# A change to a kernel

A Trainium2 kernel in raw Bass. Each change is traced through the code before it is run; then its result is given, and at the end why.

## The inputs

From the reference program:

~~~python
D_MODEL = 2048
BATCH = 1
SEQ = 256
DEPTH = 1
N_HEADS = 16
QK_NOPE_DIM = 128
QK_ROPE_DIM = 64
QK_HEAD_DIM = QK_NOPE_DIM + QK_ROPE_DIM
V_HEAD_DIM = 128
Q_LORA_RANK = 512
KV_LORA_RANK = 512
ROPE_THETA = 10000.0
Q_BLOCK = 128
POOL_WINDOWS = (2, 4, 8, 16)
POOL_GROUPS = 4
POOL_GROUP_DIM = D_MODEL // 8
POOL_WIDTH = POOL_GROUPS * POOL_GROUP_DIM
N_BRANCHES = 2
D_FF = (8 * D_MODEL + 3 * 256 - 1) // (3 * 256) * 256
EPS = 1e-6
IN_SPLITS = (Q_LORA_RANK, KV_LORA_RANK, QK_ROPE_DIM, POOL_WIDTH, N_BRANCHES * D_MODEL)
D_IN = sum(IN_SPLITS)
CHUNK = 64
SB_HEADS = 8
SB_HEAD_DIM = 128
SB_WIDTH = SB_HEADS * SB_HEAD_DIM
SGU_GROUPS = 8
SGU_GROUP_DIM = 128
SGU_WIDTH = SGU_GROUPS * SGU_GROUP_DIM
SGU_LEN = 128
D_FF_2 = 4 * D_MODEL
IN_COLS = 3 * SB_WIDTH + 2 * SGU_WIDTH + 2 * D_MODEL
_drawn_inputs = setup_inputs
def setup_inputs(seed=0):
    out = dict(first_inputs(seed))
    for name, value in second_inputs(seed + 1).items():
        if name != "x":
            out[name + "_2"] = value
    return out
def setup_inputs(seed=0):
    import zlib
    import numpy as np
    out = dict(_drawn_inputs(seed))
    spreads = {}
    factors = {'attn_norm_g': 4.413,
     'b_gate': 8.0,
     'q_a_norm_g': 8.0,
     'kv_a_norm_g': 8.0,
     'q_norm_g': 8.0,
     'k_norm_g': 8.0,
     'pool_scale': 14.532,
     'ffn_norm_g': 12.816,
     'g_q_2': 200.0,
     'g_k_2': 200.0,
     'sgu_ln_g_2': 38.384,
     'sgu_ln_b_2': 200.0,
     'b_spatial_2': 31.616,
     'g_mix_2': 5.24,
     'g_ff_2': 8.0}
    for name, (base, spread) in spreads.items():
        noise = np.random.default_rng([zlib.crc32(name.encode()), seed]).standard_normal(out[name].shape)
        drawn = base * np.exp(spread * noise) if base else spread * noise
        out[name] = __import__('jax').numpy.asarray(drawn.astype(out[name].dtype))
    for name, factor in factors.items():
        out[name] = (out[name] * factor).astype(out[name].dtype)
    return out
~~~

## The kernel

This version passes the check below. Parts that the changes do not touch are left out, as marked.

~~~python
# ... lines 1 to 3 stand in the diff
F32 = mybir.dt.float32
F32R = mybir.dt.float32r
I32 = mybir.dt.int32
ALU = mybir.AluOpType
ACT = mybir.ActivationFunctionType
AX = mybir.AxisListType
P = 128
TOK = 2
S = TOK * P
D = 2048
KC = D // P
N = 512
# ... lines 16 to 38 left out
RAW = 4
SPLIT = 4
# ... lines 41 to 43 left out
NB1 = D_FF // N
# ... lines 45 to 54 stand in the diff
TAIL = [(0, 3 * N, 4 * N), (1, 3 * N, 3 * N + 256), (1, 3 * N + 256, 4 * N)]
T_QK, T_WS, T_US, T_FF2 = NB1, NB1 + 4, NB1 + 5, 7
COPIES1 = 4 * (TURNS1 - 1) + 1
# ... lines 58 to 90 left out
class At:
    def __init__(self, name, i=0):
        gran = panel = 0
        for stage, turns, panels in PLAN:
            sizes = [k // 2 for k, _ in panels]
            if stage == name:
                break
            gran += turns * sum(sizes)
            panel += turns * len(panels)
        self.i, self.panels = i, panels
        self.gran0, self.panel0 = gran, panel
        self.starts = [sum(sizes[:p]) for p in range(len(sizes) + 1)]
        self.per = self.starts[-1]
        assert turns == 1 or self.per % (2 * RAW) == 0
    def gran(self, p, k=0):
        return self.i * self.per + (self.gran0 + self.starts[p] + k)
    def slot(self, p, k=0):
        return (self.gran0 + self.starts[p] + k) % SPLIT
    def raw_slot(self, p, k=0):
        return (self.gran0 + self.starts[p] + k) // 2 % RAW
    def loads(self, p, k=0):
        gran = self.gran0 + self.starts[p] + k
        return self.i * (16 * self.per // (2 * RAW)) + 16 * (gran // (2 * RAW) + (gran < KR_END))
    def end(self, p):
        return self.gran(p, self.panels[p][0] // 2)
    def panel(self, p):
        return self.i * len(self.panels) + (self.panel0 + p)
    def pair(self, p):
        return (self.panel0 + p) % 2
def two_blocks(nc, x, positions, attn_norm_g, w_in, b_gate, q_a_norm_g, w_q_b, kv_a_norm_g, w_kv_b,
# ... lines 121 to 125 left out
    def place(name, shape, dtype=F32, offset=None):
        size = 4 * int(np.prod(shape[1:]))
        if offset is None:
            offset = at_byte[0]
            at_byte[0] += (size + 31) // 32 * 32
        return nc.alloc_sbuf_tensor_at(name, shape, dtype, offset=offset)
    xres = place("xres", [P, TOK, D])
    lhs_hi = place("lhs_hi", [P, KC, S], F32R)
    lhs_lo = place("lhs_lo", [P, KC, S], F32R)
    raw = place("raw", [P, RAW, 4, N])
    w_hi = place("w_hi", [P, SPLIT, 2, N], F32R)
    w_lo = place("w_lo", [P, SPLIT, 2, N], F32R)
# ... lines 138 to 140 left out
    act_at = at_byte[0]
    act_t = place("act_t", [P, KC, S])
    low_at = at_byte[0]
# ... lines 144 to 161 left out
    x_pairs = place("x_pairs", [P, 4, 2, S], F32, mix_at + 4 * 6144)
    t_hi = place("t_hi", [P, 4, N], F32R, mix_at + 4 * 4096)
# ... lines 164 to 170 stand in the diff
    one_lo = place("one_lo", [P, 4, P], F32R, k_rope_at)
# ... lines 172 to 283 left out
    hi_ready = sem("hi_ready")
    lo_ready = sem("lo_ready")
# ... lines 286 to 305 left out
    lhs_hi_ready = sem("lhs_hi_ready")
    lhs_ready = sem("lhs_ready")
# ... lines 308 to 358 left out
    s_sums_ready = sem("s_sums_ready")
    s_hi_ready = sem("s_hi_ready")
    s_ready = sem("s_ready")
    t_sum_ready = sem("t_sum_ready")
    t_hi_ready = sem("t_hi_ready")
    t_lo_ready = sem("t_lo_ready")
    t_used = sem("t_used")
# ... lines 366 to 393 left out
    def unit(u):
# ... lines 395 to 410 stand in the diff
        return ap.rearrange("(t p) n -> p t n", p=P)
    block = nc.Block()
    with block:
        @block.sync
        def _(sp):
            def load(at, p, w, col, row0=0, groups=None, skipped=0):
                kch, n = at.panels[p]
                for g in range(kch // 4) if groups is None else groups:
                    k = 2 * g
                    sp.wait_ge(lo_ready, at.gran(p, k) + 2 - skipped)
                    rows = w[bass.ds(row0 + g * 4 * P, 4 * P), bass.ds(col, n)]
                    sp.dma_start(raw[:, at.raw_slot(p, k), :, 0:n],
                                 rows.rearrange("(c p) n -> p c n", p=P)
                                 ).then_inc(raw_loaded[at.raw_slot(p, k)], 16)
# ... lines 425 to 434 left out
            for b in range(4):
# ... lines 436 to 441 left out
                if b < 2:
                    rows = w1[b * 4 * P:(b + 1) * 4 * P, COL_POOL:COL_POOL + N].rearrange("(c p) n -> p c n", p=P)
                    sp.dma_start(raw[:, b, 0:2, :], rows[:, 0:2]).then_inc(raw_first[b], 16)
                    sp.dma_start(raw[:, b, 2:4, :], rows[:, 2:4]).then_inc(raw_loaded[b], 16)
# ... lines 446 to 580 left out
            last = At("ffn2_last")
# ... lines 582 to 590 left out
        def _(pool):
# ... lines 592 to 701 left out
            def add_part(j, i):
                pool.wait_ge(sums_copied, i * 3 + (COPIES1 + j + 1))
                pool.sem_inc(moving, 1)
                pool.dma_start(xres[:, :, j * N:(j + 1) * N], gates, accum_op=ALU.add).then_inc(parts_added, 16)
# ... lines 706 to 718 left out
        def _(act):
            def hi(at, p, k0, k1, after_panel=None):
                for k in range(k0, k1):
                    width = at.panels[p][1] if after_panel is None else after_panel
                    act.wait_ge(raw_loaded[at.raw_slot(p, k)], at.loads(p, k))
                    act.wait_ge(gran_used, at.gran(p, k) + 1)
                    h = (at.gran0 + at.starts[p] + k) % 2
                    nc.scalar.activation(w_hi[:, at.slot(p, k), :, 0:width],
                                         raw[:, at.raw_slot(p, k), 2 * h:2 * h + 2, 0:width],
                                         ACT.Copy).then_inc(hi_ready, 1)
# ... lines 729 to 742 left out
            def x_norm(n_roots):
                root(n_roots, x_inv, x_inv)
# ... lines 745 to 747 left out
            def first_half(b):
                act.wait_ge(raw_first[b], 16)
                act.wait_ge(gran_used, at.gran(0, 2 * b) + 1)
                nc.scalar.activation(w_hi[:, at.slot(0, 2 * b), :, :], raw[:, b, 0:2, :],
                                     ACT.Copy).then_inc(hi_ready, 1)
            def scaled_pieces(kq):
                for p in (2 * kq, 2 * kq + 1):
                    t = p % 2
                    act.wait_ge(scaled, p + 1)
                    nc.scalar.activation(lhs_hi[:, 4 * kq:4 * kq + 4, t * P:(t + 1) * P],
                                         mix[:, t, kq * N:(kq + 1) * N].rearrange("p (c t) -> p c t", c=4),
                                         ACT.Copy).then_inc(lhs_hi_ready, 1)
            def moved_block(n, kq, free):
                act.wait_ge(row_moved[n % 2], pool_moves(n))
                if HALVED[n]:
# ... lines 763 to 769 stand in the diff
            def bridge(r, at, p, nxt, between=None):
                n = 4 * (r - 1)
                for kq in range(2):
                    hi(at, p, 4 + 2 * kq, 6 + 2 * kq)
                    moved_block(n + kq, kq, at.gran(p, 2 * kq + 2) + SPLIT)
# ... lines 775 to 813 left out
            def hi_kr(k0, k1):
                act.wait_ge(kr_loaded, 16)
                for k in range(k0, k1):
                    act.wait_ge(gran_used, at.gran(KR, k) + 1)
                    nc.scalar.activation(w_hi[:, at.slot(KR, k), :, 0:P], kr_raw[:, 2 * k:2 * k + 2, :],
                                         ACT.Copy).then_inc(hi_ready, 1)
# ... lines 820 to 842 left out
            nxt = At("pool")
# ... lines 844 to 965 left out
            at, nxt = At("out"), At("ffn_first")
# ... lines 967 to 973 left out
            def hid_turn(b, c0=0, first=0, split=False, dst=low_hi):
                if split:
                    act.wait_ge(last_moved_pool, 128)
                    act.wait_ge(last_moved_sp, 128)
                else:
                    act.wait_ge(moved, (b + first) * 256 + 256)
                nc.scalar.activation(hid_rows(dst, c0), turn_out.rearrange("p a n i -> p n a i"),
                                     ACT.Copy).then_inc(hid_hi_ready, 1)
# ... lines 982 to 987 left out
            def hi_ordinary(at, u, i):
                p, k = unit(u)
                if i is not None:
                    act.wait_ge(up_loaded[at.raw_slot(p, k)], up_loads(i, u))
                hi(at, p, k, k + 2)
            def hi_seven(at, u, i):
                p, k = unit(u)
                r = at.raw_slot(p, k)
                act.wait_ge(raw_loaded[r], at.loads(p, k))
                if i is not None:
                    act.wait_ge(up_loaded[r], up_loads(i, u))
# ... lines 999 to 1010 stand in the diff
                if j >= 2:
                    act.wait_ge(sums_added[j - 2], i * 16 + 16)
# ... lines 1013 to 1025 stand in the diff
                nc.scalar.activation(first_product, aux[:, 0, :], ACT.Copy).then_inc(product_copied, 1)
# ... lines 1027 to 1029 left out
                    nc.scalar.activation(act_f[:, t, :], gates[:, t, :], ACT.Sigmoid, scale=x_inv[:, t:t + 1])
# ... lines 1031 to 1037 stand in the diff
                copy_sums(at, 1, i, first)
                nxt = At("ffn", i + 1)
                hi_ordinary(nxt, 0, i + 1)
                copy_sums(at, 2, i)
                hi_seven(nxt, 1, i + 1)
# ... lines 1043 to 1051 left out
            hi(at, 1, 4, 6)
# ... lines 1053 to 1058 stand in the diff
            block(At("ffn", 0), 0, True)
# ... lines 1060 to 1066 stand in the diff
            hi(at, 6, 0, 2)
            hid_turn(NB1 - 1, 4, split=True)
# ... lines 1069 to 1095 left out
            def qk_moved(b):
                act.wait_ge(moved, 256 * (T_QK + b))
                nc.scalar.activation(hid_rows(qk_t, 4 * b), turn_out.rearrange("p a n i -> p n a i"),
                                     ACT.Copy).then_inc(moved_taken, 1)
# ... lines 1100 to 1102 left out
            for p in range(1, 10):
# ... lines 1104 to 1117 left out
                elif p <= 8:
# ... lines 1119 to 1123 left out
                    if p == 6:
                        act.wait_ge(moved, 256 * (T_WS))
                        nc.scalar.activation(ws_t.rearrange("p g (a i) -> p g a i", a=4),
                                             turn_out.rearrange("p a n i -> p n a i"),
                                             ACT.Copy).then_inc(moved_taken, 1)
# ... lines 1129 to 1150 left out
            def head2(at, p, head, last=False):
# ... lines 1152 to 1161 left out
                nc.scalar.activation(z_hi[:], z_pos, ACT.Copy).then_inc(z_hi_ready, 1)
# ... lines 1163 to 1166 left out
                if last:
                    for kq in range(2):
                        act.wait_ge(gran_used, at.gran(p, 2 * kq + 2) + SPLIT)
# ... lines 1170 to 1173 left out
                if last:
                    act.wait_ge(gran_used, at.gran(p, 6) + SPLIT)
# ... lines 1176 to 1196 left out
            at, nxt = At("out2"), At("ffn2_first")
# ... lines 1198 to 1204 left out
            at, first = At("ffn2_first"), At("ffn2", 0)
            hi(at, 1, 0, 3)
            x_norm(18)
            hi(at, 1, 3, 4)
# ... lines 1209 to 1221 stand in the diff
                for t in range(TOK):
# ... lines 1223 to 1226 left out
            def copy_part(at, j, i):
                panel_done(at, 2 + j)
                if j == 0:
                    act.wait_ge(flipped, i * 2 + (NB1 + T_FF2 + 3))
# ... lines 1231 to 1251 stand in the diff
                hi(at, 2, 2, 4)
                act.wait_ge(gates_ready, n + 1)
                relu_squares(gates)
                hi(at, 3, 0, 1)
# ... lines 1256 to 1263 stand in the diff
                    hid_turn(b + 2, 0, T_FF2 - 1, dst=last_hi)
                copy_part(at, 1, i)
                hi(at, 5, 0, 4)
                if last:
                    copy_part(at, 2, i)
                    hi(at, 6, 0, 2)
                    hid_turn(b + 3, 4, T_FF2 - 1, dst=last_hi)
# ... lines 1271 to 1282 stand in the diff
            block2(at, TURNS2 - 1, True)
# ... lines 1284 to 1286 left out
        def _(dve):
            v = nc.vector
            def lo(at, p, k0, k1, width=None):
                for k in range(k0, k1):
                    n = at.panels[p][1] if width is None else width
                    h = (at.gran0 + at.starts[p] + k) % 2
                    dve.wait_ge(hi_ready, at.gran(p, k) + 1)
                    v.tensor_tensor(w_lo[:, at.slot(p, k), :, 0:n],
                                    raw[:, at.raw_slot(p, k), 2 * h:2 * h + 2, 0:n],
                                    w_hi[:, at.slot(p, k), :, 0:n].bitcast(F32),
                                    ALU.subtract).then_inc(lo_ready, 1)
            def panel_done(at, p):
                dve.wait_ge(gran_used, at.end(p) + SPLIT)
            def inverse_root(n_roots, dst, src, count, between=None):
                v.tensor_scalar(dst, src, 1.0 / count, EPS, ALU.mult, ALU.add).then_inc(ms_ready, 1)
# ... lines 1302 to 1306 left out
            def x_norm(n_sums, n_roots, between=None):
                dve.wait_ge(sumsq, n_sums + 1)
                v.tensor_reduce(ss[:, 0:2], x_ss, AX.X, ALU.add)
                dve.drain()
                inverse_root(n_roots, x_inv, ss[:, 0:2], D, between)
                dve.sem_inc(x_inv_ready, 1)
# ... lines 1313 to 1317 left out
            def refill(n_hi, kq):
                dve.wait_ge(lhs_hi_ready, n_hi + kq + 1)
                c = slice(4 * kq, 4 * kq + 4)
                v.tensor_tensor(lhs_lo[:, c, :], act_t[:, c, :], lhs_hi[:, c, :].bitcast(F32),
                                ALU.subtract).then_inc(lhs_ready, 2)
# ... lines 1323 to 1331 left out
            def moved_block(n_hi, n, kq):
                dve.wait_ge(lhs_hi_ready, n_hi + 2 * kq + 2)
                v.tensor_tensor(hid_rows(lhs_lo, 4 * kq), turn_t[n % 2].rearrange("p a n i -> p n a i"),
                                hid_rows(lhs_hi, 4 * kq).bitcast(F32), ALU.subtract).then_inc(lhs_ready, 2)
# ... lines 1336 to 1517 left out
            nxt = At("pool")
# ... lines 1519 to 1714 left out
            def hid_turn(b, c0=0, dst=(low_hi, low_lo)):
                dve.wait_ge(hid_hi_ready, b + 1)
                v.tensor_tensor(hid_rows(dst[1], c0), turn_out.rearrange("p a n i -> p n a i"),
                                hid_rows(dst[0], c0).bitcast(F32), ALU.subtract).then_inc(moved_taken, 1)
            def flip(b, src, dst=turn_in, n_split=0):
                if b is not None:
                    dve.wait_ge(moved, (b - n_split) * 256)
# ... lines 1722 to 1738 stand in the diff
                v.tensor_tensor(t[:, T2], raw[:, r, B21], t[:, T1], ALU.subtract)
                dve.drain()
                v.tensor_tensor(t[:, T4], raw[:, r, B22], t[:, T2], ALU.subtract)
                dve.drain().then_inc(t_sum_ready, 1)
            def lo_blocks(at, u):
                p, k = unit(u)
                dve.wait_ge(hi_ready, at.gran(p, k) + 2)
# ... lines 1746 to 1763 stand in the diff
                v.tensor_tensor(hid, q0[:], first_product.unsqueeze(1).broadcast_to([P, 2, N]), ALU.add)
                dve.drain().then_inc(evac_done, 1)
# ... lines 1766 to 1772 stand in the diff
                v.tensor_tensor(gates[:, 1], q1[:, 0, :], gates[:, 1], ALU.add)
                dve.drain().then_inc(evac_done, 1)
                v.tensor_tensor(gates[:, 1], aux[:, 1, :], gates[:, 1], ALU.add)
                dve.drain().then_inc(evac_done, n_aux)
                dve.sem_inc(gates_ready, 1)
# ... lines 1778 to 1805 left out
                flip(b, by_chunk(hid))
# ... lines 1807 to 1821 stand in the diff
                a12, a22 = x_pairs[:, :, 1, 0:P], x_pairs[:, :, 1, P:S]
                v.tensor_tensor(s_sum[:, S1], a21, a22, ALU.add)
                v.tensor_tensor(s_sum[:, S3], a21, a11, ALU.subtract)
                dve.drain()
                v.tensor_tensor(s_sum[:, S2], s_sum[:, S1], a11, ALU.subtract)
# ... lines 1827 to 1859 stand in the diff
            lo(at, 3, 0, 1)
# ... lines 1861 to 1969 left out
            def head2(at, p, head, last=False):
# ... lines 1971 to 1984 left out
                v.tensor_tensor(z_lo[:], z_pos, z_hi[:].bitcast(F32), ALU.subtract).then_inc(keep_ready, 1)
# ... lines 1986 to 1991 left out
                v.tensor_tensor(z_neg, z_neg, aux[:, 1, 0:384], ALU.subtract).then_inc(log_a, 1)
# ... lines 1993 to 2036 left out
            def relu_square(at, b, src):
# ... lines 2038 to 2041 left out
# ... lines 2042 to 2111 stand in the diff
                    lo(at, 5, 0, 4)
                    lo(at, 6, 0, 2)
                    hid_turn(b + 3, 4, (last_hi, last_lo))
                    lo(at, 6, 2, 4)
                    add_x(at, 5, 3 * N)
# ... lines 2117 to 2131 stand in the diff
            block2(at, TURNS2 - 1, True)
# ... lines 2133 to 2141 left out
        def _(pe):
            def granule(at, p, k, left, c0, ps, start=True, stop=True, low_part=None):
# ... lines 2144 to 2147 left out
                pe.wait_ge(hi_ready, at.gran(p, k) + 1)
# ... lines 2149 to 2155 left out
                pe.wait_ge(lo_ready, at.gran(p, k) + 1 + LO_CREDIT)
# ... lines 2157 to 2173 left out
            wide, low = (lhs_hi, lhs_lo), (low_hi, low_lo)
            def turn(dst, src):
                return nc.tensor.transpose(dst, src, ident[0:src.shape[0], :])
            def gemm_after(at, f, n_hi):
                bank_free(at, 0)
                for g in range(4):
                    pe.wait_ge(lhs_hi_ready, n_hi + 2 * g + 2)
# ... lines 2181 to 2366 left out
            for p in range(1, 4):
                gemm(at, p, wide)
            pe.sem_inc(t_used, 2)
# ... lines 2370 to 2376 stand in the diff
                for c in range(2):
                    k, ch = k0 + c, 2 * u + c
                    s = at.slot(p, k)
                    parts = [(t, w, slice(t * P, (t + 1) * P)) for w in range(2) for t in range(TOK)]
# ... lines 2381 to 2400 stand in the diff
                        mm = nc.tensor.matmul(bank, s, t, start=begins and first and a, stop=last and z)
                    return mm
# ... lines 2403 to 2421 stand in the diff
                mm = product(aux[:, 0, :], tokens(0, c), block_of(B12), True)
                if last:
                    mm.then_inc(products, 1)
                product(q0[:, 0, :], tokens(0, c + 1), block_of(B22), fresh)
                product(aux[:, 3, :], form(S4), block_of(B21), fresh).then_inc(gran_used, 2)
                if last:
# ... lines 2428 to 2434 stand in the diff
                    mm.then_inc(products, 1)
                else:
                    second()
                product(aux[:, 2, :], tokens(1, c + 1), sum_of(T4), fresh).then_inc(t_used, 1)
            def copied(n):
                return sums_copied, n
            def block(at, i, first=False, last=False):
# ... lines 2442 to 2445 left out
                    pe.wait_ge(evac_done, at.panel(0) + EVAC_CREDIT)
# ... lines 2447 to 2457 stand in the diff
                pe.wait_ge(moved_taken, i + 1)
                for j in range(4):
                    gemm(at, 2 + j, low, free=None if j < 2 or (last and j == 3) else copied(i * 4 + (j - 1)))
# ... lines 2461 to 2522 left out
            for p in range(1, 4):
                gemm(at, p, wide)
# ... lines 2525 to 2547 stand in the diff
                    gemm(at, 2, low, groups=[g])
# ... lines 2549 to 2555 stand in the diff
            block2(at, TURNS2 - 1)
# ... lines 2557 to 2561 left out
            for n, (t, c0, c1) in enumerate(TAIL):
                tok, cs = slice(t * P, (t + 1) * P), slice(c0 - 3 * N, c1 - 3 * N)
                for ch in range(8):
                    s, c = at.slot(9, ch // 2), ch % 2
                    if n == 0 and c == 0:
                        pe.wait_ge(hi_ready, at.gran(9, ch // 2) + 1)
                        pe.wait_ge(lo_ready, at.gran(9, ch // 2) + 1 + LO_CREDIT)
# ... lines 2569 to 2605 left out
~~~

## The check

Each version is built for the chip and then run in the instruction-level simulator with its race detector on. The run must end, and the outputs must be finite and agree with the reference within bounds. A version can fail by a data race, a semaphore race, a deadlock, NaN or inf, wrong values, a read of memory that it has not written, or a refusal by the build. The simulator fills memory that was never written with NaN and refuses most reads of bytes that still belong to an earlier tile.

## Change 1, to the kernel above

~~~diff
--- before.py
+++ after.py
@@ -1,3 +1,4 @@
+from collections import namedtuple
 import numpy as np
 import concourse.bass as bass
 from concourse import mybir
@@ -45,10 +46,11 @@
 NB2 = D_FF2 // N
 TURNS1 = NB1 - 1
 TURNS2 = NB2 // 2 - 1
-SEVEN = (1, 3, 5, 7)
-FIVE = (1, 3, 4, 6, 7)
-SIX = (0, 1, 3, 4, 6, 7)
-MAIN = {SEVEN: SEVEN, FIVE: FIVE[1:], SIX: FIVE[1:]}
+Turn = namedtuple("Turn", "units wide base odd")
+UP1 = Turn((1, 3, 4, 6, 7), False, 0, 0)
+UP2_FIRST = Turn((1, 3, 4, 6, 7), True, 0, 0)
+UP2 = Turn((0, 1, 3, 4, 6, 7), True, -(TURNS1 + 1), 1)
+MAIN = (3, 4, 6, 7)
 T1, T3, T2, T4 = range(4)
 S1, S2, S3, S4 = range(4)
 B12, B21, B22 = 1, 2, 3
@@ -164,7 +166,10 @@
     t_at = [mix_at + 4 * 6144, act_at]
     t_lo = [place(f"t_lo{b}", [P, 4, N], F32R, t_at[b]) for b in range(2)]
     t_sum = [place(f"t_sum{b}", [P, 4, N], F32, t_at[b]) for b in range(2)]
-    t_his = [t_hi, place("t_hi1", [P, 4, N], F32R, act_at + 4 * 2048)]
+    t_hi1 = place("t_hi1", [P, 4, N], F32R, act_at + 4 * 2048)
+    t_hi2 = place("t_hi2", [P, 2, 2, 2, N], F32R, low_at)
+    t_his = [t_hi[:].rearrange("p (h f) n -> p h f n", h=2), t_hi1[:].rearrange("p (h f) n -> p h f n", h=2),
+             t_hi2[:, :, 1]]
     one_pair = place("one_pair", [P, 2, S], F32, act_at + 4 * 2048)
     one_sum = place("one_sum", [P, 4, P], F32, act_at + 4 * 2560)
     one_hi = place("one_hi", [P, 4, P], F32R, arena_at + 4 * 1536)
@@ -395,16 +400,13 @@
         return u // 4, 2 * (u % 4)
     def up_loads(i, u):
         return i * 32 + (u // 4 * 16 + 16)
-    def sevens(i, u, units):
-        n = units.index(u)
-        if units == SEVEN:
-            return i * len(SEVEN) + n
-        if units == FIVE:
-            return TURNS1 * len(SEVEN) + n
-        return i * len(SIX) + (n + TURNS1 * len(SEVEN) + len(FIVE) - (TURNS1 + 1) * len(SIX))
-    def buffer_of(u, units):
-        b = (units.index(u) + (units == SIX)) % 2
-        return t_sum[b], t_his[0 if units == SEVEN else b], t_lo[b]
+    def sevens(i, u, turn):
+        return i * len(turn.units) + (turn.units.index(u) + turn.base)
+    def sums_free(i, u, turn):
+        return sevens(i, u, turn) + (2 if u == 1 and turn != UP2 else 1)
+    def buffer_of(u, turn):
+        b = (turn.units.index(u) + turn.odd) % 2
+        return t_sum[b], t_his[b if turn.wide else 2 * b], t_lo[b]
     def two_slots(ring, at, p, k):
         return ring[:, at.slot(p, k):at.slot(p, k) + 2].rearrange("p s c n -> p (s c) n")
     def token_rows(ap):
@@ -763,7 +765,7 @@
                     act.wait_ge(half_moved[n % 2], sp_moves(n))
                 act.wait_ge(gran_used, free)
                 nc.scalar.activation(hid_rows(lhs_hi, 4 * kq), turn_t[n % 2].rearrange("p a n i -> p n a i"),
-                                     ACT.Copy).then_inc(lhs_hi_ready, 2)
+                                     ACT.Copy).then_inc(lhs_hi_ready, 3)
             def refill(kq):
                 nc.scalar.activation(lhs_hi[:, 4 * kq:4 * kq + 4, :], act_t[:, 4 * kq:4 * kq + 4, :],
                                      ACT.Copy).then_inc(lhs_hi_ready, 1)
@@ -999,12 +1001,12 @@
                 act.wait_ge(gran_used, at.gran(p, k) + 2)
                 nc.scalar.activation(two_slots(w_hi, at, p, k)[:, 1:4], raw[:, r, 1:4], ACT.Copy
                                      ).then_inc(hi_ready, 2)
-            def hi_sums(u, i, units=SEVEN):
-                t, t_high, _ = buffer_of(u, units)
-                act.wait_ge(t_used, sevens(i, u, units) + (2 if units == SEVEN else 1))
+            def hi_sums(u, i, turn=UP1):
+                t, t_high, _ = buffer_of(u, turn)
+                act.wait_ge(t_used, sums_free(i, u, turn))
                 for h in range(2):
-                    act.wait_ge(t_sum_ready, sevens(i, u, units) * 2 + (h + 1))
-                    nc.scalar.activation(t_high[:, 2 * h:2 * h + 2], t[:, 2 * h:2 * h + 2], ACT.Copy
+                    act.wait_ge(t_sum_ready, sevens(i, u, turn) * 2 + (h + 1))
+                    nc.scalar.activation(t_high[:, h], t[:, 2 * h:2 * h + 2], ACT.Copy
                                          ).then_inc(t_hi_ready, 1)
             def copy_sums(at, j, i, first=False):
                 panel_done(at, 2 + j)
@@ -1013,13 +1015,17 @@
                 elif not first:
                     act.wait_ge(sums_added[j + 2], i * 16)
                 nc.scalar.activation(sums[:, j % 2], pairs[at.pair(2 + j)][:], ACT.Copy).then_inc(sums_copied, 1)
-            def unit_pairs(at, i):
-                for u in (2, 4, 6):
-                    hi_ordinary(at, u, i)
-                    hi_seven(at, u + 1, i)
-                    hi_sums(u + 1, i)
-                    if u == 4:
-                        hid_turn(i)
+            def up_units(at, i):
+                hi_ordinary(at, 2, i)
+                hi_sums(3, i)
+                hi_seven(at, 3, i)
+                hi_seven(at, 4, i)
+                hi_sums(4, i)
+                hid_turn(i)
+                hi_ordinary(at, 5, i)
+                for u in (6, 7):
+                    hi_seven(at, u, i)
+                    hi_sums(u, i)
             def block_sigmoids(at, i):
                 hi(at, 2, 0, 2)
                 act.wait_ge(products, i * 3 + 1)
@@ -1031,7 +1037,7 @@
                 act.drain().then_inc(act_ready, 1)
                 hi(at, 4, 0, 2)
             def block(at, i, first=False):
-                unit_pairs(at, i)
+                up_units(at, i)
                 block_sigmoids(at, i)
                 copy_sums(at, 0, i, first)
                 hi(at, 5, 0, 2)
@@ -1053,6 +1059,8 @@
             act.wait_ge(s_sums_ready, 1)
             nc.scalar.activation(s_hi[:], s_sum[:], ACT.Copy).then_inc(s_hi_ready, 1)
             hi(at, 1, 6, 8)
+            act.wait_ge(s_sums_ready, 2)
+            nc.scalar.activation(one_hi[:], one_sum[:], ACT.Copy).then_inc(s_hi_ready, 1)
             hi_ordinary(At("ffn", 0), 0, 0)
             hi_sums(1, 0)
             hi_seven(At("ffn", 0), 1, 0)
@@ -1060,7 +1068,7 @@
             with act.Fori(1, NB1 - 2) as i:
                 block(At("ffn", i), i)
             at, nxt = At("ffn_last"), At("in2")
-            unit_pairs(at, NB1 - 2)
+            up_units(at, NB1 - 2)
             block_sigmoids(at, NB1 - 2)
             copy_sums(at, 0, NB1 - 2)
             hi(at, 5, 0, 2)
@@ -1209,13 +1217,13 @@
             act.wait_ge(x_inv_ready, 4)
             gate_function(at, 0, NB1, ACT.Relu, pairs[at.pair(0)][:])
             hi(at, 1, 4, 6)
-            act.wait_ge(s_sums_ready, 2)
+            act.wait_ge(s_sums_ready, 3)
             nc.scalar.activation(s_hi[:], s_sum[:], ACT.Copy).then_inc(s_hi_ready, 1)
             hi(at, 1, 6, 8)
-            act.wait_ge(s_sums_ready, 3)
+            act.wait_ge(s_sums_ready, 4)
             nc.scalar.activation(one_hi[:], one_sum[:], ACT.Copy).then_inc(s_hi_ready, 1)
             hi_ordinary(first, 0, None)
-            hi_sums(1, TURNS1, FIVE)
+            hi_sums(1, TURNS1, UP2_FIRST)
             hi_seven(first, 1, None)
             gate_function(at, 1, NB1 + 1, ACT.Relu, pairs[at.pair(1)][:])
             def relu_squares(rows):
@@ -1231,21 +1239,21 @@
                 if j > 0 or not isinstance(i, int) or i > 0:
                     act.wait_ge(parts_added, i * 48 + 16 * j)
                 nc.scalar.activation(gates, pairs[at.pair(2 + j)][:], ACT.Copy).then_inc(sums_copied, 1)
-            def block2(at, i, last=False, units=SIX):
+            def block2(at, i, last=False, turn=UP2):
                 n = i + TURNS1
                 b = i * 2 + NB1
                 act.wait_ge(gran_used, at.gran(0) + SPLIT)
                 hid_turn(b, 0, T_FF2 - 1)
                 hi_ordinary(at, 2, None)
-                hi_sums(3, n, units)
+                hi_sums(3, n, turn)
                 hi_seven(at, 3, None)
                 hi_seven(at, 4, None)
-                hi_sums(4, n, units)
+                hi_sums(4, n, turn)
                 hi_ordinary(at, 5, None)
                 hid_turn(b + 1, 4, T_FF2 - 1)
                 for u in (6, 7):
                     hi_seven(at, u, None)
-                    hi_sums(u, n, units)
+                    hi_sums(u, n, turn)
                 hi(at, 2, 0, 2)
                 act.wait_ge(products, n * 3 + 1)
                 nc.scalar.activation(first_product, aux[:, 0, :], ACT.Copy).then_inc(product_copied, 1)
@@ -1256,8 +1264,8 @@
                 relu_squares(hid)
                 hi(at, 3, 1, 4)
                 copy_part(at, 0, i)
-                if units == FIVE:
-                    act.wait_ge(s_sums_ready, 4)
+                if turn == UP2_FIRST:
+                    act.wait_ge(s_sums_ready, 5)
                     nc.scalar.activation(zero_hi[:], zero_sum[:], ACT.Copy).then_inc(s_hi_ready, 1)
                 hi(at, 4, 0, 4)
                 if last:
@@ -1271,12 +1279,12 @@
                     hi(at, 6, 2, 4)
                 else:
                     nxt = At("ffn2", i + 1)
-                    hi_sums(0, n + 1, SIX)
+                    hi_sums(0, n + 1, UP2)
                     copy_part(at, 2, i)
                     hi_seven(nxt, 0, None)
-                    hi_sums(1, n + 1, SIX)
+                    hi_sums(1, n + 1, UP2)
                     hi_seven(nxt, 1, None)
-            block2(At("ffn2", 0), 0, units=FIVE)
+            block2(At("ffn2", 0), 0, turn=UP2_FIRST)
             with act.Fori(1, TURNS2 - 1) as i:
                 block2(At("ffn2", i), i)
             at = At("ffn2_last")
@@ -1722,17 +1730,20 @@
                 v.transpose(dst.rearrange("p f n i -> p n f i"), src).then_inc(flipped, 1)
             def by_chunk(rows):
                 return rows.rearrange("p t (c d) -> p c t d", c=4)
+            def lo_two(at, p, k):
+                dve.wait_ge(hi_ready, at.gran(p, k) + 2)
+                v.tensor_tensor(two_slots(w_lo, at, p, k), raw[:, at.raw_slot(p, k)],
+                                two_slots(w_hi, at, p, k).bitcast(F32), ALU.subtract).then_inc(lo_ready, 2)
             def lo_ordinary(at, u):
-                p, k = unit(u)
-                lo(at, p, k, k + 2)
-            def sums_seven(at, u, i, units=SEVEN):
+                lo_two(at, *unit(u))
+            def sums_seven(at, u, i, turn=UP1):
                 p, k = unit(u)
                 r = at.raw_slot(p, k)
-                t = buffer_of(u, units)[0]
+                t = buffer_of(u, turn)[0]
                 dve.wait_ge(raw_loaded[r], at.loads(p, k))
-                if units == SEVEN:
+                if not turn.wide:
                     dve.wait_ge(up_loaded[r], up_loads(i, u))
-                dve.wait_ge(t_used, sevens(i, u, units) + 1)
+                dve.wait_ge(t_used, sums_free(i, u, turn))
                 v.tensor_tensor(t[:, T1:T3 + 1], raw[:, r, 0].unsqueeze(1).broadcast_to([P, 2, N]),
                                 raw[:, r, B12:B21 + 1], ALU.subtract)
                 dve.drain().then_inc(t_sum_ready, 1)
@@ -1746,18 +1757,18 @@
                 v.tensor_tensor(two_slots(w_lo, at, p, k)[:, 1:4], raw[:, at.raw_slot(p, k), 1:4],
                                 two_slots(w_hi, at, p, k)[:, 1:4].bitcast(F32), ALU.subtract
                                 ).then_inc(lo_ready, 2)
-            def lo_sums(u, i, units=SEVEN):
-                t, t_high, t_low = buffer_of(u, units)
+            def lo_sums(u, i, turn=UP1):
+                t, t_high, t_low = buffer_of(u, turn)
                 for h in range(2):
-                    dve.wait_ge(t_hi_ready, sevens(i, u, units) * 2 + (h + 1))
+                    dve.wait_ge(t_hi_ready, sevens(i, u, turn) * 2 + (h + 1))
                     v.tensor_tensor(t_low[:, 2 * h:2 * h + 2], t[:, 2 * h:2 * h + 2],
-                                    t_high[:, 2 * h:2 * h + 2].bitcast(F32), ALU.subtract).then_inc(t_lo_ready, 1)
+                                    t_high[:, h].bitcast(F32), ALU.subtract).then_inc(t_lo_ready, 1)
             def unit_pair(at, u, i):
                 lo_ordinary(at, u)
                 sums_seven(at, u + 1, i)
                 lo_blocks(at, u + 1)
                 lo_sums(u + 1, i)
-            def recombine(at, i, n_aux=4, units=SEVEN):
+            def recombine(at, i, n_aux=4, turn=UP1):
                 q0, q1 = pairs[at.pair(0)], pairs[at.pair(1)]
                 dve.wait_ge(product_copied, i + 1)
                 dve.wait_ge(products, i * 3 + 2)
@@ -1766,7 +1777,7 @@
                 dve.wait_ge(products, i * 3 + 3)
                 v.tensor_tensor(gates, q1[:], hid[:, 1].unsqueeze(1).broadcast_to([P, 2, N]), ALU.add)
                 dve.drain()
-                dve.wait_ge(t_used, sevens(i, units[-1], units) + 3)
+                dve.wait_ge(t_used, sevens(i, 7, turn) + 3)
                 v.tensor_tensor(hid[:, 1], aux[:, 2, :], gates[:, 1], ALU.add)
                 v.tensor_tensor(gates[:, 0], aux[:, 3, :], gates[:, 0], ALU.add)
                 dve.drain()
@@ -1807,15 +1818,23 @@
             dve.drain()
             dve.sem_inc(side_go, 1)
             at, first = At("ffn_first"), At("ffn", 0)
-            def s_forms(at, units):
+            def pair_forms(c, pair, sums_to):
+                v.tensor_tensor(pair[:], lhs_hi[:, c:c + 2, :].bitcast(F32), lhs_lo[:, c:c + 2, :].bitcast(F32), ALU.add)
+                dve.drain()
+                a11, a21 = pair[:, 0, 0:P], pair[:, 0, P:S]
+                a12, a22 = pair[:, 1, 0:P], pair[:, 1, P:S]
+                v.tensor_tensor(sums_to[:, S1], a21, a22, ALU.add)
+                v.tensor_tensor(sums_to[:, S3], a21, a11, ALU.subtract)
+                dve.drain()
+                v.tensor_tensor(sums_to[:, S2], sums_to[:, S1], a11, ALU.subtract)
+                dve.drain()
+                v.tensor_tensor(sums_to[:, S4], a12, sums_to[:, S2], ALU.subtract)
+                dve.drain().then_inc(s_sums_ready, 1)
+            def s_forms(at):
                 def pairs_of(lhs):
-                    if units == SEVEN:
-                        return lhs[:].rearrange("p (q f) s -> p q f s", f=4)[:, :, 2:4, :].bitcast(F32)
                     return lhs[:, 4:KC, :].rearrange("p (g c) s -> p g c s", c=6)[:, :, 2:6, :].bitcast(F32)
-                whole = x_pairs[:]
-                if units != SEVEN:
-                    whole = whole.rearrange("p (g q) f s -> p g (q f) s", g=2)
-                v.tensor_tensor(whole, pairs_of(lhs_hi), pairs_of(lhs_lo), ALU.add)
+                v.tensor_tensor(x_pairs[:].rearrange("p (g q) f s -> p g (q f) s", g=2), pairs_of(lhs_hi),
+                                pairs_of(lhs_lo), ALU.add)
                 dve.drain()
                 lo(at, 1, 0, 2)
                 a11, a21 = x_pairs[:, :, 0, 0:P], x_pairs[:, :, 0, P:S]
@@ -1827,33 +1846,46 @@
                 dve.drain()
                 v.tensor_tensor(s_sum[:, S4], a12, s_sum[:, S2], ALU.subtract)
                 dve.drain().then_inc(s_sums_ready, 1)
-            x_norm(3, 11, lambda: s_forms(At("ffn_first"), SEVEN))
+            x_norm(3, 11, lambda: s_forms(At("ffn_first")))
             lo(at, 1, 2, 4)
             silu_gate(at, 0, 0)
             lo(at, 1, 4, 6)
+            pair_forms(2, one_pair, one_sum)
             dve.wait_ge(s_hi_ready, 1)
             v.tensor_tensor(s_lo[:], s_sum[:], s_hi[:].bitcast(F32), ALU.subtract)
             dve.drain().then_inc(s_ready, 1)
             lo(at, 1, 6, 8)
             sums_seven(first, 1, 0)
+            dve.wait_ge(s_hi_ready, 2)
+            v.tensor_tensor(one_lo[:], one_sum[:], one_hi[:].bitcast(F32), ALU.subtract)
+            dve.drain().then_inc(s_ready, 1)
             lo_ordinary(first, 0)
             lo_sums(1, 0)
             times_up(at, 1, None, lambda: lo_blocks(first, 1))
             def block(at, i, n_aux=4):
-                unit_pair(at, 2, i)
-                unit_pair(at, 4, i)
+                sums_seven(at, 3, i)
+                lo_ordinary(at, 2)
+                lo_sums(3, i)
+                lo_blocks(at, 3)
+                sums_seven(at, 4, i)
+                lo_blocks(at, 4)
+                lo_sums(4, i)
                 hid_turn(i)
-                unit_pair(at, 6, i)
-                lo(at, 2, 0, 2)
+                lo_ordinary(at, 5)
+                for u in (6, 7):
+                    sums_seven(at, u, i)
+                    lo_blocks(at, u)
+                    lo_sums(u, i)
+                lo_two(at, 2, 0)
                 recombine(at, i, n_aux)
             with dve.Fori(0, NB1 - 2) as i:
                 at, nxt = At("ffn", i), At("ffn", i + 1)
                 block(at, i)
-                lo(at, 3, 0, 2)
+                lo_two(at, 3, 0)
                 gate_rows(i + 1)
-                lo(at, 4, 0, 2)
+                lo_two(at, 4, 0)
                 up_rows(i + 1)
-                lo(at, 5, 0, 2)
+                lo_two(at, 5, 0)
                 unit_pair(nxt, 0, i + 1)
             at, nxt = At("ffn_last"), At("in2")
             block(at, NB1 - 2, 1)
@@ -2042,70 +2074,58 @@
                 dve.drain().then_inc(evac_done, 1)
                 dve.sem_inc(hid_ready, 1)
                 flip(b + T_FF2, by_chunk(hid), n_split=1)
-            def pair_forms(c, pair, sums_to):
-                v.tensor_tensor(pair[:], lhs_hi[:, c:c + 2, :].bitcast(F32), lhs_lo[:, c:c + 2, :].bitcast(F32), ALU.add)
-                dve.drain()
-                a11, a21 = pair[:, 0, 0:P], pair[:, 0, P:S]
-                a12, a22 = pair[:, 1, 0:P], pair[:, 1, P:S]
-                v.tensor_tensor(sums_to[:, S1], a21, a22, ALU.add)
-                v.tensor_tensor(sums_to[:, S3], a21, a11, ALU.subtract)
-                dve.drain()
-                v.tensor_tensor(sums_to[:, S2], sums_to[:, S1], a11, ALU.subtract)
-                dve.drain()
-                v.tensor_tensor(sums_to[:, S4], a12, sums_to[:, S2], ALU.subtract)
-                dve.drain().then_inc(s_sums_ready, 1)
             first = At("ffn2", 0)
-            x_norm(5, 18, lambda: s_forms(At("ffn2_first"), FIVE))
+            x_norm(5, 18, lambda: s_forms(At("ffn2_first")))
             lo(at, 1, 2, 4)
             relu_square(at, NB1, pairs[at.pair(0)][:])
             lo(at, 1, 4, 6)
             pair_forms(2, one_pair, one_sum)
-            dve.wait_ge(s_hi_ready, 2)
+            dve.wait_ge(s_hi_ready, 3)
             v.tensor_tensor(s_lo[:], s_sum[:], s_hi[:].bitcast(F32), ALU.subtract)
             dve.drain().then_inc(s_ready, 1)
             lo(at, 1, 6, 8)
-            sums_seven(first, 1, TURNS1, FIVE)
-            dve.wait_ge(s_hi_ready, 3)
+            sums_seven(first, 1, TURNS1, UP2_FIRST)
+            dve.wait_ge(s_hi_ready, 4)
             v.tensor_tensor(one_lo[:], one_sum[:], one_hi[:].bitcast(F32), ALU.subtract)
             dve.drain().then_inc(s_ready, 1)
             lo_ordinary(first, 0)
-            lo_sums(1, TURNS1, FIVE)
+            lo_sums(1, TURNS1, UP2_FIRST)
             lo_blocks(first, 1)
             relu_square(at, NB1 + 1, pairs[at.pair(1)][:])
-            def block2(at, i, last=False, units=SIX):
+            def block2(at, i, last=False, turn=UP2):
                 n = i + TURNS1
                 b = i * 2 + NB1
                 hid_turn(b)
-                sums_seven(at, 3, n, units)
+                sums_seven(at, 3, n, turn)
                 lo_ordinary(at, 2)
-                lo_sums(3, n, units)
+                lo_sums(3, n, turn)
                 lo_blocks(at, 3)
-                sums_seven(at, 4, n, units)
+                sums_seven(at, 4, n, turn)
                 lo_blocks(at, 4)
-                lo_sums(4, n, units)
+                lo_sums(4, n, turn)
                 lo_ordinary(at, 5)
                 for u in (6, 7):
-                    sums_seven(at, u, n, units)
+                    sums_seven(at, u, n, turn)
                     lo_blocks(at, u)
-                    lo_sums(u, n, units)
+                    lo_sums(u, n, turn)
                 hid_turn(b + 1, 4)
                 lo(at, 2, 0, 2)
-                if units == SIX:
+                if turn == UP2:
                     dve.wait_ge(parts_added, i * 48)
-                recombine(at, n, 3, units)
+                recombine(at, n, 3, turn)
                 lo(at, 2, 2, 4)
                 dve.wait_ge(act_ready, b + 3)
                 flip(b + (2 + T_FF2), by_chunk(gates), n_split=1)
                 lo(at, 3, 0, 4)
-                if units == FIVE:
+                if turn == UP2_FIRST:
                     pair_forms(0, zero_pair, zero_sum)
                 lo(at, 4, 0, 4)
                 dve.wait_ge(act_ready, b + 4)
                 flip(b + (3 + T_FF2), by_chunk(hid), n_split=1)
                 if last:
                     hid_turn(b + 2, 0, (last_hi, last_lo))
-                if units == FIVE:
-                    dve.wait_ge(s_hi_ready, 4)
+                if turn == UP2_FIRST:
+                    dve.wait_ge(s_hi_ready, 5)
                     v.tensor_tensor(zero_lo[:], zero_sum[:], zero_hi[:].bitcast(F32), ALU.subtract)
                     dve.drain().then_inc(s_ready, 1)
                 if last:
@@ -2117,15 +2137,15 @@
                 else:
                     nxt = At("ffn2", i + 1)
                     lo(at, 5, 0, 2)
-                    sums_seven(nxt, 0, n + 1, SIX)
+                    sums_seven(nxt, 0, n + 1, UP2)
                     lo(at, 5, 2, 4)
-                    lo_sums(0, n + 1, SIX)
-                    sums_seven(nxt, 1, n + 1, SIX)
+                    lo_sums(0, n + 1, UP2)
+                    sums_seven(nxt, 1, n + 1, UP2)
                     lo_blocks(nxt, 0)
                     add_x(at, 5, 3 * N)
                     lo_blocks(nxt, 1)
-                    lo_sums(1, n + 1, SIX)
-            block2(At("ffn2", 0), 0, units=FIVE)
+                    lo_sums(1, n + 1, UP2)
+            block2(At("ffn2", 0), 0, turn=UP2_FIRST)
             with dve.Fori(1, TURNS2 - 1) as i:
                 block2(At("ffn2", i), i)
             at = At("ffn2_last")
@@ -2370,7 +2390,7 @@
             at = At("ffn_first")
             gemm_after(at, 3, 20)
             gemm(at, 1, wide)
-            def ordinary(at, u, units=SEVEN):
+            def ordinary(at, u, turn=UP1):
                 p, k0 = unit(u)
                 q0 = pairs[at.pair(0)]
                 bank = {(0, 0): aux[:, 3, :], (0, 1): q0[:, 0, :], (1, 0): aux[:, 1, :], (1, 1): aux[:, 2, :]}
@@ -2381,20 +2401,20 @@
                     pe.wait_ge(hi_ready, at.gran(p, k) + 1)
                     for t, w, tok in parts:
                         nc.tensor.matmul(bank[t, w], lhs_hi[:, ch, tok], w_hi[:, s, w, :],
-                                         start=c == 0 and (u == 0 or (units == SIX and u == 2 and (t, w) == (1, 0))), stop=False)
+                                         start=c == 0 and (u == 0 or (turn == UP2 and u == 2 and (t, w) == (1, 0))), stop=False)
                     for t, w, tok in parts:
                         nc.tensor.matmul(bank[t, w], lhs_lo[:, ch, tok], w_hi[:, s, w, :], start=False, stop=False)
                     pe.wait_ge(lo_ready, at.gran(p, k) + 1 + LO_CREDIT)
                     for t, w, tok in parts:
                         mm = nc.tensor.matmul(bank[t, w], lhs_hi[:, ch, tok], w_lo[:, s, w, :], start=False,
-                                              stop=u == (6 if units == SEVEN else 5) and c == 1 and (t, w) == (1, 0))
+                                              stop=u == 5 and c == 1 and (t, w) == (1, 0))
                     mm.then_inc(gran_used, 1)
-            def seven(at, u, i, units=SEVEN):
+            def seven(at, u, i, turn=UP1):
                 p, k = unit(u)
                 q0, q1 = pairs[at.pair(0)], pairs[at.pair(1)]
                 b_hi, b_lo = two_slots(w_hi, at, p, k), two_slots(w_lo, at, p, k)
-                first, last, c = u == units[0], u == units[-1], 2 * u
-                fresh = units == SIX
+                first, last, c = u == turn.units[0], u == 7, 2 * u
+                fresh = turn == UP2
                 def product(bank, s_pair, t_pair, begins):
                     for s, t, a, z in ((s_pair[0], t_pair[0], True, False), (s_pair[1], t_pair[0], False, False),
                                        (s_pair[0], t_pair[1], False, True)):
@@ -2403,19 +2423,19 @@
                 def tokens(t, ch):
                     return lhs_hi[:, ch, t * P:(t + 1) * P], lhs_lo[:, ch, t * P:(t + 1) * P]
                 def form(f):
-                    if units != SEVEN and u == 0:
+                    if u == 0:
                         return zero_hi[:, f, :], zero_lo[:, f, :]
-                    if units != SEVEN and u == 1:
+                    if u == 1:
                         return one_hi[:, f, :], one_lo[:, f, :]
-                    m = MAIN[units].index(u)
+                    m = MAIN.index(u)
                     return s_hi[:, f, m, :], s_lo[:, f, m, :]
                 def block_of(f):
                     return b_hi[:, f, :], b_lo[:, f, :]
                 def sum_of(f):
-                    _, t_high, t_low = buffer_of(u, units)
-                    return t_high[:, f, :], t_low[:, f, :]
+                    _, t_high, t_low = buffer_of(u, turn)
+                    return t_high[:, f // 2, f % 2, :], t_low[:, f, :]
                 def second():
-                    pe.wait_ge(t_lo_ready, sevens(i, u, units) * 2 + 2)
+                    pe.wait_ge(t_lo_ready, sevens(i, u, turn) * 2 + 2)
                     return product(q0[:, 1, :], form(S2), sum_of(T2), True)
                 pe.wait_ge(hi_ready, at.gran(p, k) + 2)
                 pe.wait_ge(lo_ready, at.gran(p, k) + 2 + LO_CREDIT)
@@ -2428,7 +2448,7 @@
                     second().then_inc(products, 1)
                 if u == 0:
                     bank_free(at, 1)
-                pe.wait_ge(t_lo_ready, sevens(i, u, units) * 2 + 1)
+                pe.wait_ge(t_lo_ready, sevens(i, u, turn) * 2 + 1)
                 product(q1[:, 0, :], form(S1), sum_of(T1), True)
                 mm = product(q1[:, 1, :], form(S3), sum_of(T3), True)
                 if last:
@@ -2447,11 +2467,11 @@
                 ordinary(at, 0)
                 if first:
                     bank_free(at, 1)
-                    pe.wait_ge(s_ready, 1)
+                    pe.wait_ge(s_ready, 2)
                 else:
                     pe.wait_ge(sums_copied, i * 4)
                 for u in range(1, 8):
-                    if u in SEVEN:
+                    if u in UP1.units:
                         seven(at, u, i)
                     else:
                         ordinary(at, u)
@@ -2525,23 +2545,23 @@
             at = At("ffn2_first")
             gemm_after(at, 7, 48)
             gemm(at, 1, wide)
-            def block2(at, i, units=SIX):
+            def block2(at, i, turn=UP2):
                 n = i + TURNS1
-                if units == FIVE:
+                if turn == UP2_FIRST:
                     bank_free(at, 0)
-                    ordinary(at, 0, units)
+                    ordinary(at, 0, turn)
                     bank_free(at, 1)
-                    pe.wait_ge(s_ready, 3)
+                    pe.wait_ge(s_ready, 4)
                 else:
                     pe.wait_ge(sums_copied, i * 3 + COPIES1)
-                    pe.wait_ge(s_ready, 4)
+                    pe.wait_ge(s_ready, 5)
                     bank_free(at, 0)
-                    seven(at, 0, n, units)
+                    seven(at, 0, n, turn)
                 for u in range(1, 8):
-                    if u in units:
-                        seven(at, u, n, units)
+                    if u in turn.units:
+                        seven(at, u, n, turn)
                     else:
-                        ordinary(at, u, units)
+                        ordinary(at, u, turn)
                 bank_free(at, 2)
                 for g in range(2):
                     pe.wait_ge(moved_taken, i * 2 + (NB1 + T_FF2 + 1 + g))
@@ -2549,7 +2569,7 @@
                 gemm(at, 3, low)
                 for j in range(2, 4):
                     gemm(at, 2 + j, low, free=copied(i * 3 + (COPIES1 + j - 1)))
-            block2(At("ffn2", 0), 0, FIVE)
+            block2(At("ffn2", 0), 0, UP2_FIRST)
             with pe.Fori(1, TURNS2 - 1) as i:
                 block2(At("ffn2", i), i)
             at = At("ffn2_last")
~~~

### Trace

1. The hunks in order:
- Import `namedtuple`. `SEVEN/FIVE/SIX` become `UP1`, `UP2_FIRST`, `UP2`, and `MAIN` becomes (3, 4, 6, 7).
- `t_hi2` is placed at `low_at`, and `t_his` gains a third view.
- `sevens`, `sums_free` and `buffer_of` are rewritten (semaphores `t_used`, `t_sum_ready`, `t_hi_ready`, `t_lo_ready`).
- ACT `moved_block`: `lhs_hi_ready` is incremented by 3 instead of 2.
- ACT: `hi_sums`, `up_units`, the new `one_hi` copy, and `s_sums_ready` targets 2, 3, 4, 5.
- DVE: `lo_two`, `sums_seven`, `lo_sums`, `recombine`, `pair_forms` moved earlier, `s_forms`, the new order in `block`, and `s_hi_ready` targets 1 to 5.
- PE: `ordinary`, `seven`, `form`, `sum_of`, and `s_ready` targets 2, 4, 5 (PSUM banks `aux`, `pairs`).

2. Numbering of the sums. With T = TURNS1, `UP1` gives 5i + n for turns 0..T-1, so the last is 5T - 1. `UP2_FIRST` at i = T gives 5T..5T + 4. `UP2` first runs at n = T + 1: 6(T + 1) - (T + 1) + idx = 5T + 5 + idx. The numbering has no gap and no repeat.

3. Are the two sum buffers freed in time? `pe.sem_inc(t_used, 2)` starts the count and each `seven` adds 1. Use m may overwrite use m-2, so it needs 2 + (m-1) = m + 1, the default. Five uses per turn alternate 0,1,0,1,0, and the next turn's u = 1 takes buffer 0 again, right after u = 7. It needs m + 2, which `sums_free` gives for u == 1. For `UP2`, `odd` = 1 gives u = 0 buffer 1 after `UP2_FIRST`'s u = 7 in buffer 0, and six uses keep the alternation. `recombine` waits `sevens(i, 7, turn) + 3`, which is all uses through u = 7. This closes.

4. Counts of the forms. DVE raises `s_sums_ready` in `s_forms` (1), `pair_forms` (2), then `s_forms` (3), `pair_forms` (4) and `pair_forms(0, ...)` (5). ACT waits 1, 2, 3, 4, 5 and raises `s_hi_ready` after each. DVE waits 1, 2, 3, 4, 5, and `s_ready` reaches 2 before the first `seven`, then 4 and 5. PE waits 2, 4, 5. Is there a cycle in the first prologue? DVE's `pair_forms` waits on nothing of the second ACT copy, and ACT's copy precedes `hi_sums(1, 0)`. None is seen.

5. Does `t_hi2` overlap live hid rows? The view `[:, :, 1]` covers floats 1024..2047 and 3072..4095 from `low_at`. `hid_turn(i)` writes four chunks of 256 tokens, 1024 floats from the start of `low_hi`. Whether `low_lo` starts at float 2048 depends on lines left out, so this stays open. `hid_turn(NB1 - 1, 4, ...)` reaches chunks 4..7 only after all units of the last turn.

6. The stop and start flags. `ordinary` units in `UP1` are now 0, 2, 5, so `stop=u == 5` fits both kinds. In `UP1`, `first` is u = 1 and `last` is u = 7. In `form`, u = 1 takes `one_hi`/`one_lo`, and MAIN.index covers 3, 4, 6, 7. Whether another arena tile overwrites `one_hi` in the first FFN stands in left-out lines.

7. Now the `moved_block` increment. ACT writes `hid_rows(lhs_hi, 4 * kq)` and then does `.then_inc(lhs_hi_ready, 3)`. The readers are unchanged. DVE has `dve.wait_ge(lhs_hi_ready, n_hi + 2 * kq + 2)` before it reads `hid_rows(lhs_hi, 4 * kq)`, and PE's `gemm_after` has `pe.wait_ge(lhs_hi_ready, n_hi + 2 * g + 2)`. Could another line use the extra 1? The other increments stay as they were (`scaled_pieces` adds 1 per piece, two per quarter, `refill` adds 1), and so do the constants 20 and 48 in `gemm_after`. No hunk changes a consumer.

8. Count one group of four blocks from n_hi. With increments of 3 the values are 3, 6, 9, 12.
- kq = 0: DVE needs 2, met by block 0.
- kq = 1: DVE needs 4, met by block 1 at 6.
- kq = 2: DVE needs 6, already met by block 1 at 6, while block 2 has not been written.
- kq = 3: DVE needs 8, met by block 2 at 9, while block 3 has not been written.

The count also runs 4 too high after the group. In the next use of `lhs_hi_ready` the wait for n_hi + 2 holds before any new block is copied.

9. Could something else order the DVE read of block 2 after the ACT write? DVE's `moved_block` has only that one wait. ACT's copy waits for `row_moved`, possibly `half_moved`, and `gran_used`, so it may well come later. An intervening DVE `lo` waits on `hi_ready`; ACT's `bridge` issues `hi` before each `moved_block`, so that `hi_ready` value does not cover the following copy. DVE's own bridge is left out, but the drift of 4 affects later groups and `gemm_after` too. For PE the wait on `lhs_ready` from DVE does not help, since DVE itself runs early.

10. Which kind of failure? The increments all come from ACT in order and no wait asks for more than is reached, so nothing hangs, and no two engines compete to meet a wait. What is lost is the order between ACT's write of `lhs_hi` and the reads by DVE and PE: read-after-write across engines. The Trainium skill's architecture page says engines run in parallel and synchronize only through semaphores, so nothing else restores it. `lhs_hi` was written before, so stale bytes rather than NaN would be read. The race detector reports the access before the final comparison.

11. Weighing: the rewritten FFN counting closes in steps 2 to 4 and 6, with the overlays of steps 5 and 6 partly unseen. The `lhs_hi_ready` increment of 3 against waits spaced by 2 is met earlier in the run, at the moved blocks before the FFN, and leaves `lhs_hi` unordered. The forecast is a data race on `lhs_hi`, with wrong values as the lesser alternative.

Verdict before the run: it fails with a data race (chance of passing: 3 in 100).

### Result

The version failed with a data race.

~~~text
RaceCondition: Single-core race (core 0)
READ(arena_70) without proper synchronization with prior op WRITE(arena_70) that updates row_moved0 to 272, but this READ only waited on row_moved0 >= 256. The prior op is SDMA packets on SWDGE queue 0 (qPoolDynamic) engines 0,1,2,3,4,5,6,7,8,9,10,11,12,13,14,15 (#226 on engine 0).
Prior Instruction I-1389 :  PL DMACopy wait:S[lhs_ready]>=18 out=[dt.float32@arena_70_set+5120:[[6144, 32], [1, 256]]] in=[dt.float32@arena_70_set+4096:[[6144, 32], [1, 256]]] queue=qPoolDynamic mode=Copy oob_is_err=True cce_op=AluOpType.bypass single_packet=False ant_dge_precooked=False  update:S[row_moved0]+=16
Current Instruction I-6212 : DVE TensorTensor out=[dt.float32r@lhs_lo_51_set+2048:[[4096, 128], [1, 1024]]] in=[dt.float32@arena_70_set+5120:[[6144, 128], [32, 8], [256, 4], [1, 32]], dt.float32@lhs_hi_50_set+2048:[[4096, 128], [1, 1024]]] op=AluOpType.subtract  update:S[lhs_ready]+=2
~~~

## Trying a fix

Steps 7 to 9 found this fault: ACT's `moved_block` adds 3 to `lhs_hi_ready` against waits spaced by 2. The message shows it at the DVE subtract I-6212, which reads `arena_70` with only `row_moved0` >= 256 behind it, while the copy I-1389 brings it to 272. Returning the increment to 2 restores every count.

~~~diff
--- before.py
+++ after.py
@@ -766,5 +766,5 @@
                 act.wait_ge(gran_used, free)
                 nc.scalar.activation(hid_rows(lhs_hi, 4 * kq), turn_t[n % 2].rearrange("p a n i -> p n a i"),
-                                     ACT.Copy).then_inc(lhs_hi_ready, 3)
+                                     ACT.Copy).then_inc(lhs_hi_ready, 2)
             def refill(kq):
                 nc.scalar.activation(lhs_hi[:, 4 * kq:4 * kq + 4, :], act_t[:, 4 * kq:4 * kq + 4, :],
~~~

With 2 per block, the DVE wait for `n_hi + 2 * kq + 2` is met only by the ACT copy of that same block, which itself waited for `row_moved`; the later constants 20 and 48 fit again. The patch adds no risk of its own. What remains is a fault hidden behind this one: the placement of `t_hi2` over the `low_at` rows, the life of `one_hi` and `one_lo` in the first FFN, or a wait in left-out lines. Chance of passing: 87 in 100.

The patched version passed the check.

The run confirms that `.then_inc(lhs_hi_ready, 2)` removes the race, and no second fault showed; the patched version was not run on a chip. It cures the fault: each DVE subtract in `moved_block` again follows ACT's copy of its own block. It adds no order beyond that of the kernel before the change and gives up nothing but the increment of 3. The printed code shows no other place to mend. No run tested the other hunks singly.

## Why change 1 failed

The deciding rule comes from the code: where a wait on a count is all that orders a reader after its data, the count must not be reachable before the increment that follows that data. DVE's printed `moved_block` has no wait on `row_moved`. Before the change it got the order after the move into `turn_t[n % 2]` through ACT's copy of the same block, whose increments of 2 gave 2, 4, 6, 8. With increments of 3 the wait for 6 at kq = 2 is met by block 1, before ACT has waited for the move of block 2. The subtract I-6212 is that block: its `lhs_hi` and `lhs_lo` operands start at element 2048, which is chunk 8 of 256, or 4 * kq at kq = 2.

A chip could be harmed too: the Trainium skill's architecture page says engines synchronize only through semaphores, and its DMA page that only the full count means the data landed. Not run on a chip.

The trace in hindsight. Steps 7 and 8 decided it, and the recount agrees with both.

Step 10 is false in "What is lost is the order between ACT's write of `lhs_hi` and the reads by DVE and PE": the same early wait also loses the order from the DMA write of `turn_t` to DVE's read, and that is the reported pair. The placement of `turn_t` is left out, but the operands of I-6212, its subtract and its `lhs_ready` += 2 match DVE's `moved_block`, so the `arena_70` operand is `turn_t[0]`. Step 11 repeats this with "leaves `lhs_hi` unordered"; that pair is unordered as well, though the message does not name it: ACT's copy of the block follows the DMA, so a DVE read ordered after that copy would have been ordered after the DMA too.

Steps 5 and 6 left the `t_hi2` and `one_hi` overlays open on left-out lines. The patched version has both and passed, so the simulator run found no fault in them. Step 9 rested partly on DVE's left-out bridge.

To carry over. When an increment on a counted semaphore changes, tabulate the count after each producer step against every unchanged wait, and list all buffers whose order the reader inherits through that wait, DMA-filled sources included.
